# A change to a kernel

A Trainium2 kernel in raw Bass. Each change is traced through the code before it is run; then its result is given, and at the end why.

## The inputs

From the reference program:

~~~python
D_MODEL = 1024
BATCH = 1
SEQ = 128
DEPTH = 1
DEC_BATCH = 1
DEC_SEQ = 2048
PAST_LEN = 256
GRID_W = 64
CHUNK = 128
D_A = 1024
H_A = 4
DH_A = D_A // H_A
D_B = 1024
G_B = 4
DG_B = D_B // G_B
N_IF = 2 * 2 * H_A
N_IN = 5 * D_A + N_IF + 3 * D_B + 2 * D_MODEL
EPS = 1e-6
kernel_name = "hybrid_mlstm_gmlp_diffusion_step"
_drawn_inputs = setup_inputs
def setup_inputs(seed: int = 0) -> dict:
    key = jax.random.key(seed)
    ks = jax.random.split(key, 20)
    nrm = lambda k, shape, s: jax.random.normal(k, shape, jnp.float32) * s
    f_bias = jnp.linspace(3.0, 6.0, H_A, dtype=jnp.float32)
    b_if = jnp.stack([nrm(ks[9], (DEPTH, 2, H_A), 0.1),
                      f_bias + nrm(ks[10], (DEPTH, 2, H_A), 0.1)], axis=2)
    return {
        "x_prompt": nrm(ks[0], (BATCH, SEQ, D_MODEL), 1.0),
        "x_sample": nrm(ks[1], (DEC_BATCH, DEC_SEQ, D_MODEL), 1.0),
        "c": nrm(ks[2], (DEC_BATCH, D_MODEL), 1.0),
        "state_C": nrm(ks[3], (DEC_BATCH, DEPTH, 2, H_A, DH_A, DH_A), 0.5),
        "state_n": nrm(ks[4], (DEC_BATCH, DEPTH, 2, H_A, DH_A), 0.5),
        "state_m": nrm(ks[5], (DEC_BATCH, DEPTH, 2, H_A), 1.0),
        "c_ctx": nrm(ks[6], (D_MODEL,), 1.0),
        "norm_g": 1.0 + nrm(ks[7], (DEPTH, D_MODEL), 0.02),
        "w_ada": nrm(ks[8], (DEPTH, D_MODEL, 3 * D_MODEL), 0.5 * D_MODEL ** -0.5),
        "b_ada": nrm(ks[11], (DEPTH, 3 * D_MODEL), 0.02),
        "w_in": nrm(ks[12], (DEPTH, D_MODEL, N_IN), D_MODEL ** -0.5),
        "b_if": b_if,
        "g_sgu": 1.0 + nrm(ks[13], (DEPTH, D_B), 0.02),
        "w_s": nrm(ks[14], (DEPTH, G_B, CHUNK, CHUNK), CHUNK ** -0.5),
        "b_s": 1.0 + nrm(ks[15], (DEPTH, G_B, CHUNK), 0.1),
        "w_proj_a": nrm(ks[16], (DEPTH, D_A, D_MODEL), D_A ** -0.5),
        "w_proj_b": nrm(ks[17], (DEPTH, D_B, D_MODEL), D_B ** -0.5),
        "w_out": nrm(ks[18], (DEPTH, D_MODEL, D_MODEL), D_MODEL ** -0.5),
        "norm_f": 1.0 + nrm(ks[19], (D_MODEL,), 0.02),
    }
def setup_inputs(seed=0):
    import zlib
    import numpy as np
    out = dict(_drawn_inputs(seed))
    spreads = {}
    factors = {'state_C': 8.0,
     'state_n': 4.378,
     'state_m': 6.591,
     'g_sgu': 8.0,
     'b_s': 4.942,
     'norm_f': 2.84}
    for name, (base, spread) in spreads.items():
        noise = np.random.default_rng([zlib.crc32(name.encode()), seed]).standard_normal(out[name].shape)
        drawn = base * np.exp(spread * noise) if base else spread * noise
        out[name] = __import__('jax').numpy.asarray(drawn.astype(out[name].dtype))
    for name, factor in factors.items():
        out[name] = (out[name] * factor).astype(out[name].dtype)
    return out
~~~

## The kernel

This version passes the check below. Parts that the changes do not touch are left out, as marked.

~~~python
from contextlib import ExitStack
import concourse.bass as bass
from concourse import mybir
F32 = mybir.dt.float32
F32R = mybir.dt.float32r
ALU = mybir.AluOpType
ACT = mybir.ActivationFunctionType
P = 128
D = 1024
KT = D // P
H = 4
DH = D // H
HT = DH // P
N_IF = 2 * 2 * H
CTX = 1
LAT = 16
NC = CTX + LAT
# ... lines 18 to 22 left out
DE = DH + 1
# ... lines 24 to 26 left out
def wait(eng, sem, value):
    if not (isinstance(value, int) and value <= 0):
        eng.wait_ge(sem, value)
passed = []
def wait_alone(eng, sem, value):
    if not isinstance(value, int):
        eng.wait_ge(sem, value)
        eng.sem_inc(passed[-1], 1)
    elif value > 0:
        eng.wait_ge(sem, value)
def build(nc, x_prompt, x_sample, c, state_C, state_n, state_m, c_ctx, norm_g, w_ada, b_ada, w_in, b_if,
# ... lines 38 to 41 left out
    def sem(name, software_dma=False):
        if software_dma:
            return top.enter_context(nc.semaphore(name))
        made = nc.semaphore(name)
        held.append((made, made.__enter__()))
        return held[-1][1]
# ... lines 48 to 50 left out
            def _(pool):
                for _, s in held:
                    pool.sem_clear(s)
        while held:
            held.pop()[0].__exit__(None, None, None)
    def sb(stack, name, shape, dt=F32):
        return stack.enter_context(nc.sbuf_tensor(name, shape, dt))
    def ps(stack, name, shape):
        return stack.enter_context(nc.psum_tensor(name, shape, F32))
    def dram(name, shape):
        return nc.dram_tensor(name, shape, F32, kind="Internal").ap()
    w_in2 = w_in[0]
    qT_d, kT_d, gateA_d, u_d, sga_d, sgb_d, m_d = (
        dram(n, [KT, P, TOK]) for n in
        ("qT_d", "kT_d", "gateA_d", "u_d", "sga_d", "sgb_d", "m_d"))
    v_d = dram("v_d", [TOK, D])
# ... lines 67 to 69 left out
    r_d = dram("r_d", [2 * H, TOK])
    sp_d = dram("sp_d", [2 * H, NC])
    gate_d = dram("gate_d", [2, D])
    with top:
        passed.append(top.enter_context(nc.semaphore("passed")))
        ident = sb(top, "ident", [P, P])
        mask = sb(top, "mask", [P, 2, P])
        modT = sb(top, "modT", [P, 3 * KT, 2])
        modA = sb(top, "modA", [P, KT, 2])
        with ExitStack() as st:
# ... lines 80 to 95 left out
            GRP = 4
# ... lines 97 to 132 left out
                def _(act):
                    act.wait_ge(c_loaded, 64)
                    nc.scalar.activation(csig[:, :, :], cT[:, :, :], ACT.Sigmoid).then_inc(sig_done, 1)
# ... lines 136 to 172 left out
        cols = sb(top, "cols", [P, NC, 6 * H])
        spb = sb(top, "spb", [P, 2 * H, NC])
# ... lines 175 to 177 left out
            ysp = sb(st, "ysp", [P, 2, KT, TOK], F32R)
# ... lines 179 to 199 left out
    hi_done = [sem(f"n_hi_done{s}") for s in range(2)]
    lo_done = [sem(f"n_lo_done{s}") for s in range(2)]
    with ExitStack() as st:
        xt = sb(st, "n_xt", [P, 2, D])
# ... lines 204 to 214 left out
            def _(sp):
                def step(s, n, c, stream, t0):
                    wait_alone(sp, turned[s], n)
                    src = x_prompt[0] if c is None else x_sample[0][bass.ds(c * P, P), :]
                    sp.dma_start(xt[:, s, :], src).then_inc(x_loaded[s], 16)
                chunks(sp, step)
            @block.gpsimd
            def _(pool):
                def step(s, n, c, stream, t0):
                    pool.wait_ge(var_done[s], n + 1)
                    nc.gpsimd.tensor_tensor(ss[:, s, 2:3], ss[:, s, 1:2], ss[:, s, 3:4], ALU.pow).then_inc(rstd_done[s], 1)
                nc.gpsimd.memset(ss[:, :, 3:4], -0.5).then_inc(half_made, 1)
                pool.wait_ge(half_made, 1)
                chunks(pool, step)
            @block.scalar
            def _(act):
                def step(s, n, c, stream, t0):
                    act.wait_ge(x_loaded[s], (n + 1) * 16)
                    nc.scalar.activation(sq[:, :], xt[:, s, :], ACT.Square, accum_out=ss[:, s, 0:1]).then_inc(sq_done[s], 1)
                    act.wait_ge(mod_add[s], n + 1)
                    nc.scalar.activation(hsp[:, 0, :, bass.ds(t0, P)], hx[:, s, :, :], ACT.Copy).then_inc(hi_done[s], 1)
                chunks(act, step)
# ... lines 237 to 255 left out
            def _(pe):
                def step(s, n, c, stream, t0):
                    pe.wait_ge(scaled[s], n + 1)
                    wait(pe, mod_mul[s], n)
                    for k in range(KT):
                        last = nc.tensor.transpose(pt[s][:, k, :], xt[:, s, k * P:(k + 1) * P], ident[:, :])
                    last.then_inc(turned[s], 1)
                chunks(pe, step)
NP = 4
SETS = 2
class Phase:
    def __init__(self, kind, w, cols, outs, gain=None, add=False):
        self.kind, self.w, self.cols, self.outs, self.gain, self.add = kind, w, cols, outs, gain, add
        self.iters = {"if": 1, "nat": H, "mg": KT // (2 * SETS)}.get(kind, KT // SETS)
        blocks = (NC + 1) // 2 if kind == "nat" else NB
        self.last = blocks - 1
# ... lines 272 to 287 left out
    def __init__(self, base, per):
        self.base, self.per = base, per
    def at(self, i, more=0):
        return self.base + more + (self.per * i if self.per else 0)
class Step:
    def __init__(self, e, b, p, done, ready, sig, part, stored):
        self.e, self.b, self.p = e, b, p
        self.done, self.ready, self.sig, self.part, self.stored = done, ready, sig, part, stored
def plan(phases):
    names = ("done", "ready", "sig", "part", "stored")
    base = {n: [0] * NP for n in names}
# ... lines 299 to 304 left out
        per = {n: [sum(adds(n, b) for _, b in ph.steps if b % NP == p) for p in range(NP)] for n in names}
# ... lines 306 to 319 left out
def streamed_products(nc, sem, sb, ps, tag, res, phases):
    planned, stored_total = plan(phases)
    raw_loaded = sem(f"{tag}_raw_loaded")
# ... lines 323 to 328 left out
    part = [sem(f"{tag}_part{p}") for p in range(NP)]
    stored = [sem(f"{tag}_stored{p}", software_dma=True) for p in range(NP)]
    starts_with_if = phases[0].kind == "if"
    with ExitStack() as st:
        raw = sb(st, f"{tag}_raw", [P, KT, 2 * P])
# ... lines 334 to 336 left out
        def walk(eng, body):
            for ph, steps, used in planned:
                if ph.iters == 1:
                    for s in steps:
                        body(ph, s, 0, used)
                else:
                    with eng.Fori(0, ph.iters) as i:
                        for s in steps:
                            body(ph, s, i, used)
# ... lines 346 to 359 left out
        with nc.Block() as block:
            @block.sync
            def _(sp):
                def load(n, columns):
                    wait_alone(sp, w_all_lo, n)
                    for h, src in enumerate(columns):
                        sp.dma_start(raw[:, :, h * P:(h + 1) * P],
                                     src.rearrange("(k p) n -> p k n", p=P)).then_inc(raw_loaded, 16)
# ... lines 368 to 462 left out
            def _(pe):
                def body(ph, s, i, used):
# ... lines 465 to 468 left out
                    for h in range(1 if ph.kind == "if" else 2):
                        if ph.kind == "nat" and 2 * s.b + h >= NC:
                            continue
                        for k in range(KT):
                            for j, (wp, rp) in enumerate(((1, 0), (0, 1), (0, 0))):
# ... lines 474 to 478 left out
                                else:
                                    t0, width = BLOCKS[s.b]
                                    last = nc.tensor.matmul(bank[s.p][h][:, 0:width],
# ... lines 482 to 510 left out
def gate_phase(nc, sem, sb, ps, if_d, b_if, state_m, cols_d, r_d, sp_d, new_m, ident, cols, spb):
    loaded = sem("g_loaded")
# ... lines 513 to 515 left out
    back = sem("g_back")
# ... lines 517 to 519 left out
    with ExitStack() as st:
# ... lines 521 to 529 left out
        bias = sb(st, "g_bias", [H, 2, 2])
# ... lines 531 to 538 left out
        with nc.Block() as block:
            @block.gpsimd
            def _(pool):
                nc.gpsimd.memset(keep[:, :, :, :], 1.0).then_inc(const_rows, 1)
                pool.wait_ge(const_rows, 1)
                nc.gpsimd.memset(keep[:, 0, :, 0:1], 0.0).then_inc(const_rows, 1)
                nc.gpsimd.memset(keep[:, 1, :, P - 1:P], 0.0).then_inc(const_rows, 1)
# ... lines 546 to 569 left out
            def _(pe):
                pe.wait_ge(back, 32)
                for c in range(NC):
                    if c >= 2:
                        pe.wait_ge(taken, c - 1)
                    nc.tensor.transpose(pt[c % 2][:, :], rows[:, c * P:(c + 1) * P],
                                        ident[0:6 * H, 0:6 * H]).then_inc(turned, 1)
# ... lines 577 to 591 left out
            def _(dve):
                dve.wait_ge(const_rows, 3)
                for d in range(2):
# ... lines 595 to 599 left out
                    lat, ctx = slice(CTX * P, TOK), slice(0, CTX * P)
# ... lines 601 to 635 left out
def sgu_phase(nc, sem, sb, ps, vb_d, u_d, w_s, b_s, g_sgu, ident, ysp):
# ... lines 637 to 640 left out
    v_loaded, u_loaded, sq_done, var_done, rstd_done, v_scaled, mixed, mix_read, biased, gated, hi_done, lo_done = (
        two(n) for n in ("v_loaded", "u_loaded", "sq_done", "var_done", "rstd_done", "v_scaled", "mixed",
                         "mix_read", "biased", "gated", "hi_done", "lo_done"))
    with ExitStack() as st:
# ... lines 645 to 648 left out
        vt = sb(st, "s_vt", [P, 2, D])
# ... lines 650 to 652 left out
        yt = sb(st, "s_yt", [P, 2, KT, P])
# ... lines 654 to 660 left out
        with nc.Block() as block:
            @block.sync
            def _(sp):
# ... lines 664 to 668 left out
                def step(s, n, c):
# ... lines 670 to 672 left out
                    sp.dma_start(ut[:, s, :, :], u_d[:, :, bass.ds(c * P, P)].rearrange("k p t -> p k t")
# ... lines 674 to 676 left out
            def _(pool):
                def step(s, n, c):
                    wait_alone(pool, var_done[s], n + 1)
                    nc.gpsimd.tensor_tensor(ss[:, s, 2:3], ss[:, s, 1:2], ss[:, s, 3:4], ALU.pow).then_inc(rstd_done[s], 1)
                nc.gpsimd.memset(ss[:, :, 3:4], -0.5).then_inc(half_made, 1)
                pool.wait_ge(half_made, 1)
                chunks(pool, step)
            @block.scalar
            def _(act):
                def step(s, n, c):
                    act.wait_ge(v_loaded[s], 16 * n + 16)
                    nc.scalar.activation(sq[:, :], vt[:, s, :], ACT.Square, accum_out=ss[:, s, 0:1]).then_inc(sq_done[s], 1)
                    act.wait_ge(rstd_done[s], n + 1)
                    nc.scalar.activation(vt[:, s, :], vt[:, s, :], ACT.Copy, scale=ss[:, s, 2:3]).then_inc(v_scaled[s], 1)
                    act.wait_ge(gated[s], n + 1)
                    nc.scalar.activation(ysp[:, 0, :, bass.ds(c * P, P)], yt[:, s, :, :], ACT.Copy).then_inc(hi_done[s], 1)
                chunks(act, step)
            @block.tensor
            def _(pe):
                pe.wait_ge(const_loaded, 48)
                for g in range(H):
                    last = nc.tensor.transpose(pw[:, g, :], ws[:, g, :], ident[:, :])
                last.then_inc(w_turned, 1)
                pe.wait_ge(w_taken, 1)
                def step(s, n, c):
                    pe.wait_ge(v_scaled[s], n + 1)
                    wait(pe, mix_read[s], n)
                    for k in range(KT):
                        last = nc.tensor.matmul(pm[s][:, k, :], vt[:, s, k * P:(k + 1) * P], wsT[:, k // HT, :],
                                                start=True, stop=True)
                    last.then_inc(mixed[s], 1)
                chunks(pe, step)
            @block.vector
            def _(dve):
                dve.wait_ge(w_turned, 1)
                nc.vector.tensor_copy(wsT[:, :, :], pw[:, :, :]).then_inc(w_taken, 1)
                def step(s, n, c):
                    dve.wait_ge(sq_done[s], n + 1)
                    nc.vector.tensor_scalar(ss[:, s, 1:2], ss[:, s, 0:1], 1.0 / D, EPS, ALU.mult, ALU.add).then_inc(var_done[s], 1)
                    dve.wait_ge(mixed[s], n + 1)
                    wait(dve, lo_done[s], n)
                    for k in range(KT):
                        last = nc.vector.scalar_tensor_tensor(out=yt[:, s, k, :], in0=pm[s][:, k, :], scalar=gcol[:, k:k + 1],
                                                              in1=bsb[:, k // HT, :], op0=ALU.mult, op1=ALU.add)
                    last.then_inc(mix_read[s], 1)
                    dve.wait_ge(mix_read[s], n + 1)
                    dve.wait_ge(u_loaded[s], 16 * n + 16)
                    nc.vector.tensor_tensor(yt[:, s, :, :], yt[:, s, :, :], ut[:, s, :, :], ALU.mult).then_inc(gated[s], 1)
                    dve.wait_ge(hi_done[s], n + 1)
                    nc.vector.tensor_tensor(ysp[:, 1, :, bass.ds(c * P, P)], yt[:, s, :, :],
                                            ysp[:, 0, :, bass.ds(c * P, P)].bitcast(F32), ALU.subtract).then_inc(lo_done[s], 1)
                chunks(dve, step)
def mlstm_phase(nc, sem, sb, ps, qT_d, kT_d, v_d, gate_d, r_d, state_C, state_n, new_C, new_n,
                ident, mask, cols, spb, ysp):
# ... lines 731 to 749 stand in the diff
        kt = sb(st, "m_kt", [P, 2, SL, HT, P])
        vt = sb(st, "m_vt", [P, 2, SL, DE])
        rt = sb(st, "m_rt", [P, 2, SL, P])
        gt = sb(st, "m_gt", [P, 2, HT, P])
        pr = sb(st, "m_pr", [P, 2, P])
# ... lines 755 to 882 stand in the diff
                    elif w.ctx:
                        pe.wait_ge(ctx_c_taken, 2 * w.h + 1)
                    elif d == 0:
                        pe.wait_ge(ctx_c_taken, 2 * w.h + 2)
                        wait(pe, c_updated[1], w.l)
                    else:
                        pe.wait_ge(c_updated[0], w.l + 1)
                    for a in range(HT):
                        if w.ctx:
                            nc.tensor.matmul(pc[:, a, 0:DH], vt[:, d, s, a * P:(a + 1) * P], ke[:, d, :], start=True, stop=True)
                            last = nc.tensor.matmul(pc[:, a, DH:DE], ke[:, d, a * P:(a + 1) * P], vt[:, d, s, DH:DE],
                                                    start=True, stop=True)
                        else:
# ... lines 896 to 927 stand in the diff
                            wait(dve, ctx_stored, 64 * w.h)
                        else:
# ... lines 930 to 1025 stand in the diff
        return [sem(f"o_{name}{s}") for s in range(2)]
    half_made = sem("o_half_made")
    w_loaded, w_hi, w_lo, const_loaded = two("w_loaded"), sem("o_w_hi"), sem("o_w_lo"), sem("o_const")
    m_loaded, x_loaded, m_hi, m_lo, prod, gated, added, sq_done, var_done, rstd_done, out_done = (
        two(n) for n in ("m_loaded", "x_loaded", "m_hi", "m_lo", "prod", "gated", "added", "sq_done",
                         "var_done", "rstd_done", "out_done"))
    stored = [sem(f"o_stored{s}", software_dma=True) for s in range(2)]
    with ExitStack() as st:
        raw = sb(st, "o_raw", [P, 2, D])
        wsp = sb(st, "o_wsp", [P, 2, KT, D], F32R)
        mt = sb(st, "o_mt", [P, 2, KT, P])
        msp = sb(st, "o_msp", [P, 2, 2, KT, P], F32R)
        xt = sb(st, "o_xt", [P, 2, D])
        yt = sb(st, "o_yt", [P, 2, D])
        ot = sb(st, "o_ot", [P, 2, D])
        sq = sb(st, "o_sq", [P, D])
        ss = sb(st, "o_ss", [P, 2, 4])
        gb = sb(st, "o_gb", [P, 2, D])
        nf = sb(st, "o_nf", [P, D])
        pp = [ps(st, f"o_pp{s}", [P, 2, 512]) for s in range(2)]
        def chunks(eng, step):
            step(0, 0, 0, 0, None)
            with eng.Fori(0, LAT // 2) as i:
                step(1, i, 2 * i + 1, 1, 2 * i)
                step(0, i + 1, 2 * i + 2, 1, 2 * i + 1)
        with nc.Block() as block:
            @block.sync
            def _(sp):
                for k in range(KT):
                    if k >= 2:
                        sp.wait_ge(w_lo, k - 1)
                    sp.dma_start(raw[:, k % 2, :], w_out[k * P:(k + 1) * P, :]).then_inc(w_loaded[k % 2], 16)
                sp.dma_start(gb[:, :, :], gate_d.rearrange("(a j) n -> a j n", a=1).broadcast_to([P, 2, D])).then_inc(const_loaded, 16)
                sp.dma_start(nf[:, :], norm_f.rearrange("(a n) -> a n", a=1).broadcast_to([P, D])).then_inc(const_loaded, 16)
                def step(s, n, c, j, lat):
                    wait_alone(sp, m_lo[s], n)
                    sp.dma_start(mt[:, s, :, :], m_d[:, :, bass.ds(c * P, P)].rearrange("k p t -> p k t")).then_inc(m_loaded[s], 16)
                    wait_alone(sp, added[s], n)
                    sp.dma_start(xt[:, s, :], x_prompt[0] if lat is None else x_sample[0][bass.ds(lat * P, P), :]
# ... lines 1065 to 1067 left out
            def _(pool):
                def step(s, n, c, j, lat):
# ... lines 1070 to 1072 left out
                    pool.dma_start(y_prompt[0] if lat is None else y_sample[0][bass.ds(lat * P, P), :], ot[:, s, :]
# ... lines 1074 to 1077 left out
                pool.wait_ge(stored[0], 16 * (LAT // 2 + 1))
                pool.wait_ge(stored[1], 16 * (LAT // 2))
# ... lines 1080 to 1099 left out
            def _(pe):
                pe.wait_ge(w_lo, KT)
                def step(s, n, c, j, lat):
                    pe.wait_ge(m_lo[s], n + 1)
                    wait(pe, gated[s], n)
                    for half in range(2):
                        for k in range(KT):
                            for q, (mp, wp) in enumerate(((1, 0), (0, 1), (0, 0))):
                                last = nc.tensor.matmul(pp[s][:, half, :], msp[:, s, mp, k, :],
# ... lines 1109 to 1151 left out
def kernel(**inputs):
# ... lines 1153 to 1156 left out
    arrays, args = {}, []
    for name in _INS:
        a = _np.ascontiguousarray(inputs[name])
        arrays[f"in_{name}"] = a
        args.append(nc.dram_tensor(f"in_{name}", a.shape, mybir.dt.from_np(a.dtype), kind="ExternalInput").ap())
    for i, shape in enumerate(_OUTS):
        args.append(nc.dram_tensor(f"out_{i}", shape, F32, kind="ExternalOutput").ap())
# ... lines 1164 to 1166 left out
~~~

## The check

Each version is built for the chip and then run in the instruction-level simulator with its race detector on. The run must end, and the outputs must be finite and agree with the reference within bounds. A version can fail by a data race, a semaphore race, a deadlock, NaN or inf, wrong values, a read of memory that it has not written, or a refusal by the build. The simulator fills memory that was never written with NaN and refuses most reads of bytes that still belong to an earlier tile.

## Change 1, to the kernel above

~~~diff
--- before.py
+++ after.py
@@ -731,19 +731,16 @@
     def per(name, n=2):
         return [sem(f"m_{name}{d}") for d in range(n)]
     SL = 3
-    in_loaded = [[sem(f"m_in_loaded{d}{s}") for s in range(SL)] for d in range(2)]
-    g_loaded = per("g_loaded")
-    st_loaded, st_turned, st_taken = sem("m_st_loaded"), sem("m_st_turned"), sem("m_st_taken")
+    kr_loaded, q_loaded, v_loaded, c_done = ([[sem(f"m_{n}{d}{s}") for s in range(SL)] for d in range(2)]
+                                             for n in ("kr_loaded", "q_loaded", "v_loaded", "c_done"))
+    raw_loaded, n_loaded, st_turned, st_taken = per("raw_loaded"), sem("m_n_loaded"), sem("m_st_turned"), sem("m_st_taken")
     ones_made = sem("m_ones")
-    sk_done, s_read, arg_done, e_done, p_done, ke_done = (per(n) for n in (
-        "sk_done", "s_read", "arg_done", "e_done", "p_done", "ke_done"))
-    inter_done, inter_read, intra_done, x_done, den_done, rec_done = (per(n) for n in (
-        "inter_done", "inter_read", "intra_done", "x_done", "den_done", "rec_done"))
-    c_done = [[sem(f"m_c_done{d}{s}") for s in range(SL)] for d in range(2)]
-    neg_done, c_updated, h_done, hT_done, y_done, hi_done, lo_done = (per(n) for n in (
-        "neg_done", "c_updated", "h_done", "hT_done", "y_done", "hi_done", "lo_done"))
+    (g_loaded, sk_done, masked, e_done, p_done, ke_done, inter_done, inter_read, intra_done, x_done, neg_done, den_done,
+     rec_done, c_updated, h_done, hi_done, lo_done) = (per(n) for n in (
+         "g_loaded", "sk_done", "masked", "e_done", "p_done", "ke_done", "inter_done", "inter_read", "intra_done",
+         "x_done", "neg_done", "den_done", "rec_done", "c_updated", "h_done", "hi_done", "lo_done"))
+    hT_done, gated = sem("m_hT_done"), sem("m_gated")
     ctx_c_taken, ctx_stored = sem("m_ctx_c_taken"), sem("m_ctx_stored", software_dma=True)
-    STEPS = NC
     HALF = LAT // 2
     with ExitStack() as st:
         qt = sb(st, "m_qt", [P, 2, SL, HT, P])
@@ -755,128 +752,137 @@
         ke = sb(st, "m_ke", [P, 2, DH])
         it = sb(st, "m_it", [P, 2, DE])
         xt = sb(st, "m_xt", [P, 2, DE])
+        hs = sb(st, "m_hs", [P, 2, DH])
         dn = sb(st, "m_dn", [P, 2, 2])
-        yt = sb(st, "m_yt", [P, 2, HT, P])
         cc = sb(st, "m_cc", [P, HT, DE])
         hst = sb(st, "m_hst", [P, NC, DH])
         C = sb(st, "m_C", [P, 2 * H, HT, DE])
         psk = [ps(st, f"m_psk{d}", [P, 3, P]) for d in range(2)]
-        pin = [ps(st, f"m_pin{d}", [P, DE]) for d in range(2)]
         pnu = [ps(st, f"m_pnu{d}", [P, DE]) for d in range(2)]
+        pin = ps(st, "m_pin", [P, DE])
+        phT = ps(st, "m_phT", [P, 2, HT, P])
         pc = ps(st, "m_pc", [P, 2, 512])
         raw = hst[:, 0:2 * HT, :].rearrange("p (j a) k -> p j a k", a=HT)
-        if True:
-            with nc.Block() as block:
-                @block.sync
-                def _(sp):
-                    with nc.allow_non_contiguous_dma("normalisers"):
-                        for j in range(2 * H):
-                            d, h = j // H, j % H
-                            sp.dma_start(C[:, j, :, DH], state_n[0, 0, d, h].rearrange("(a p) -> p a", p=P)
-                                         ).then_inc(ones_made, 16)
-                    for j in range(2 * H):
-                        if j >= 2:
-                            sp.wait_ge(st_turned, j - 1)
-                        sp.dma_start(raw[:, j % 2, :, :], state_C[0, 0, j // H, j % H].rearrange("(a p) k -> p a k", p=P)
-                                     ).then_inc(in_loaded[0][j % 2], 16)
-                    sp.wait_ge(ones_made, 2 * H * 16)
-                @block.gpsimd
-                def _(pool):
-                    nc.gpsimd.memset(vt[:, :, :, DH:DE], 1.0).then_inc(st_loaded, 1)
-                    wait_alone(pool, st_loaded, 1)
-                @block.tensor
-                def _(pe):
-                    for j in range(2 * H):
-                        pe.wait_ge(in_loaded[0][j % 2], 16 * (j // 2 + 1))
-                        if j >= 2:
-                            pe.wait_ge(st_taken, j - 1)
-                        for a in range(HT):
-                            for b in range(HT):
-                                last = nc.tensor.transpose(pc[:, j % 2, b * DH + a * P:b * DH + (a + 1) * P],
-                                                           raw[:, j % 2, a, b * P:(b + 1) * P], ident[:, :])
-                        last.then_inc(st_turned, 1)
-                @block.vector
-                def _(dve):
-                    for j in range(2 * H):
-                        dve.wait_ge(st_turned, j + 1)
-                        nc.vector.tensor_copy(C[:, j, :, 0:DH], pc[:, j % 2, :].rearrange("p (b v) -> p b v", b=HT)
-                                              ).then_inc(st_taken, 1)
-        def head_walk(eng, ctx_step, lat_pair):
-            with eng.Fori(0, H) as h:
-                ctx_step(h)
-                for half in range(2):
-                    with eng.Fori(half * (HALF // 2), (half + 1) * (HALF // 2)) as i:
-                        lat_pair(h, i, half)
-        class Where:
-            def __init__(self, d, h, i, sub, half):
-                self.d, self.h = d, h
-                if sub is None:
-                    self.s, self.uses, self.n, self.l, self.c = 2, h, h * STEPS, h * LAT, 0
-                    self.f = h * (HALF + d)
-                    self.join, self.ctx = d == 1, True
-                else:
-                    self.s, self.uses = sub, h * HALF + i
-                    self.l = h * LAT + 2 * i + sub
-                    self.n = h * STEPS + 1 + 2 * i + sub
-                    self.c = CTX + 2 * i + sub if d == 0 else NC - 1 - 2 * i - sub
-                    self.join, self.ctx = half == 1, False
-                    self.f = h * (HALF + d) + d + (2 * i + sub - HALF if half else 0)
-        def walk(eng, stages):
-            def ctx_step(h):
-                for f in stages:
-                    for d in range(2):
-                        f(Where(d, h, 0, None, 0))
-            def lat_pair(h, i, half):
-                for sub in range(2):
-                    for f in stages:
-                        for d in range(2):
-                            f(Where(d, h, i, sub, half))
-            head_walk(eng, ctx_step, lat_pair)
         with nc.Block() as block:
             @block.sync
             def _(sp):
-                def load(w):
-                    d, s, c, h = w.d, w.s, w.c, w.h
-                    wait_alone(sp, c_done[d][s], w.uses)
-                    base = [(qt[:, d, s, :, :], qT_d[bass.ds(HT * h, HT), :, bass.ds(c * P, P)].rearrange("a p t -> p a t")),
-                            (kt[:, d, s, :, :], kT_d[bass.ds(HT * h, HT), :, bass.ds(c * P, P)].rearrange("a p t -> p a t")),
-                            (vt[:, d, s, 0:DH], v_d[bass.ds(c * P, P), bass.ds(h * DH, DH)]),
-                            (rt[:, d, s, :], r_d[bass.ds(H * d + h, 1), bass.ds(c * P, P)].broadcast_to([P, P]))]
-                    for dst, src in base:
-                        sp.dma_start(dst, src).then_inc(in_loaded[d][s], 16)
-                    if w.join:
-                        wait_alone(sp, y_done[d], w.f)
-                        sp.dma_start(gt[:, d, :, :], gate_d[bass.ds(HT * h, HT), :, bass.ds(c * P, P)].rearrange("a p t -> p a t")
-                                     ).then_inc(g_loaded[d], 16)
-                walk(sp, [load])
-            def loaded(eng, w):
-                base = 16 * H if w.d == 0 and not w.ctx else 0
-                eng.wait_ge(in_loaded[w.d][w.s], base + 64 * w.uses + 64)
+                with nc.allow_non_contiguous_dma("normalisers"):
+                    for j in range(2 * H):
+                        d, h = j // H, j % H
+                        sp.dma_start(C[:, j, :, DH], state_n[0, 0, d, h].rearrange("(a p) -> p a", p=P)
+                                     ).then_inc(n_loaded, 16)
+                for j in range(2 * H):
+                    if j >= 2:
+                        sp.wait_ge(st_turned, j - 1)
+                    sp.dma_start(raw[:, j % 2, :, :], state_C[0, 0, j // H, j % H].rearrange("(a p) k -> p a k", p=P)
+                                 ).then_inc(raw_loaded[j % 2], 16)
+                sp.wait_ge(n_loaded, 2 * H * 16)
+            @block.gpsimd
+            def _(pool):
+                nc.gpsimd.memset(vt[:, :, :, DH:DE], 1.0).then_inc(ones_made, 1)
+                pool.wait_ge(ones_made, 1)
             @block.tensor
             def _(pe):
-                def front(w):
-                    d, s = w.d, w.s
-                    loaded(pe, w)
+                for j in range(2 * H):
+                    pe.wait_ge(raw_loaded[j % 2], 16 * (j // 2 + 1))
+                    if j >= 2:
+                        pe.wait_ge(st_taken, j - 1)
+                    for a in range(HT):
+                        for b in range(HT):
+                            last = nc.tensor.transpose(pc[:, j % 2, b * DH + a * P:b * DH + (a + 1) * P],
+                                                       raw[:, j % 2, a, b * P:(b + 1) * P], ident[:, :])
+                    last.then_inc(st_turned, 1)
+            @block.vector
+            def _(dve):
+                for j in range(2 * H):
+                    dve.wait_ge(st_turned, j + 1)
+                    nc.vector.tensor_copy(C[:, j, :, 0:DH], pc[:, j % 2, :].rearrange("p (b v) -> p b v", b=HT)
+                                          ).then_inc(st_taken, 1)
+        class Step:
+            def __init__(self, h, j=None, slot=2, pair=0, join=False):
+                self.h, self.ctx, self.join, self.s = h, j is None, join, slot
+                if j is None:
+                    self.uses, self.n, self.l, self.c = h, h * (LAT + 1), h * LAT, (0, 0)
+                    self.f, self.t = (h * HALF, h * (HALF + 1)), h * (HALF + 1)
+                    self.finish = (1,)
+                else:
+                    self.uses, self.n, self.l = h * HALF + pair, h * (LAT + 1) + 1 + j, h * LAT + j
+                    self.c = (j + CTX, NC - 1 - j)
+                    self.f, self.t = (h * HALF + j - HALF, h * (HALF + 1) + 1 + j - HALF), h * (HALF + 1) + 1 + j - HALF
+                    self.finish = (0, 1) if join else ()
+        def latent(h, at, i=0):
+            return Step(h, 2 * i + at, at % 2, i + at // 2, at >= HALF)
+        def walk(eng, turn):
+            with eng.Fori(0, H) as h:
+                ctx = Step(h)
+                turn(None, ctx, None)
+                turn(ctx, latent(h, 0), None)
+                turn(latent(h, 0), latent(h, 1), ctx)
+                with eng.Fori(0, (HALF - 2) // 2) as i:
+                    for j in (1, 2):
+                        turn(latent(h, j, i), latent(h, j + 1, i), None)
+                turn(latent(h, HALF - 1), latent(h, HALF), None)
+                turn(latent(h, HALF), latent(h, HALF + 1), None)
+                with eng.Fori(0, (HALF - 2) // 2) as i:
+                    for j in (HALF + 1, HALF + 2):
+                        turn(latent(h, j, i), latent(h, j + 1, i), latent(h, j - 1, i))
+                turn(latent(h, LAT - 1), None, latent(h, LAT - 2))
+                turn(None, None, latent(h, LAT - 1))
+        def flat(x):
+            return x.rearrange("p a n -> p (a n)")
+        with nc.Block() as block:
+            @block.sync
+            def _(sp):
+                def turn(cur, w, prev):
+                    if w is None:
+                        return
+                    s, h = w.s, w.h
+                    for d in range(2):
+                        c = w.c[d]
+                        wait_alone(sp, c_done[d][s], w.uses)
+                        for dst, src in ((kt, kT_d), (qt, qT_d)):
+                            sp.dma_start(dst[:, d, s, :, :], src[bass.ds(HT * h, HT), :, bass.ds(c * P, P)]
+                                         .rearrange("a p t -> p a t")).then_inc((kr_loaded if dst is kt else q_loaded)[d][s], 16)
+                        sp.dma_start(rt[:, d, s, :], r_d[bass.ds(H * d + h, 1), bass.ds(c * P, P)].broadcast_to([P, P])
+                                     ).then_inc(kr_loaded[d][s], 16)
+                        sp.dma_start(vt[:, d, s, 0:DH], v_d[bass.ds(c * P, P), bass.ds(h * DH, DH)]
+                                     ).then_inc(v_loaded[d][s], 16)
+                    for d in w.finish:
+                        wait_alone(sp, lo_done[d], w.f[d])
+                        sp.dma_start(gt[:, d, :, :], gate_d[bass.ds(HT * h, HT), :, bass.ds(w.c[d] * P, P)]
+                                     .rearrange("a p t -> p a t")).then_inc(g_loaded[d], 16)
+                walk(sp, turn)
+            def col(w, d, q):
+                return cols[:, bass.ds(w.c[d], 1), bass.ds((2 * q + d) * H + w.h, 1)].rearrange("p a b -> p (a b)")
+            def out_tile(w, d, part):
+                return ysp[:, part, bass.ds(HT * w.h, HT), bass.ds(w.c[d] * P, P)]
+            @block.tensor
+            def _(pe):
+                def scores(w, d):
+                    s = w.s
+                    pe.wait_ge(kr_loaded[d][s], 32 * w.uses + 32)
+                    pe.wait_ge(q_loaded[d][s], 16 * w.uses + 16)
                     wait(pe, ke_done[d], w.n)
                     for a in range(HT):
                         nc.tensor.matmul(psk[d][:, 0, :], kt[:, d, s, a, :], qt[:, d, s, a, :], start=(a == 0), stop=(a == HT - 1))
                     for a in range(HT):
                         last = nc.tensor.transpose(psk[d][:, 1 + a, :], kt[:, d, s, a, :], ident[:, :])
                     last.then_inc(sk_done[d], 1)
-                    if not w.ctx:
-                        wait(pe, c_updated[d], w.l)
-                        wait(pe, inter_read[d], w.l)
-                        for a in range(HT):
-                            last = nc.tensor.matmul(pin[d][:, :], qt[:, d, s, a, :],
-                                                    C[:, bass.ds(H * d + w.h, 1), a, :].rearrange("p a n -> p (a n)"),
-                                                    start=(a == 0), stop=(a == HT - 1))
-                        last.then_inc(inter_done[d], 1)
-                def middle(w):
-                    d, s = w.d, w.s
+                def from_state(w, d):
+                    wait(pe, c_updated[d], w.l)
+                    wait(pe, inter_read[1 - d], w.l + d)
+                    for a in range(HT):
+                        last = nc.tensor.matmul(pin[:, :], qt[:, d, w.s, a, :],
+                                                flat(C[:, bass.ds(H * d + w.h, 1), a, :]),
+                                                start=(a == 0), stop=(a == HT - 1))
+                    last.then_inc(inter_done[d], 1)
+                def within(w, d):
+                    pe.wait_ge(v_loaded[d][w.s], 16 * w.uses + 16)
                     pe.wait_ge(p_done[d], w.n + 1)
                     wait(pe, x_done[d], w.n)
-                    wait(pe, y_done[d], w.f)
-                    nc.tensor.matmul(pnu[d][:, :], pr[:, d, :], vt[:, d, s, :], start=True, stop=True).then_inc(intra_done[d], 1)
+                    nc.tensor.matmul(pnu[d][:, :], pr[:, d, :], vt[:, d, w.s, :], start=True, stop=True).then_inc(intra_done[d], 1)
+                def own_state(w, d):
+                    s = w.s
                     pe.wait_ge(ke_done[d], w.n + 1)
                     if w.ctx and d == 0:
                         wait(pe, c_updated[1], w.l)
@@ -896,32 +902,37 @@
                             last = nc.tensor.matmul(pc[:, a, 0:DE], ke[:, d, a * P:(a + 1) * P], vt[:, d, s, :],
                                                     start=True, stop=True)
                     last.then_inc(c_done[d][s], 1)
-                def back(w):
-                    d = w.d
-                    if w.join:
-                        pe.wait_ge(h_done[d], w.n + 1)
-                        for a in range(HT):
-                            last = nc.tensor.transpose(pnu[d][:, a * P:(a + 1) * P], xt[:, d, a * P:(a + 1) * P], ident[:, :])
-                        last.then_inc(hT_done[d], 1)
-                walk(pe, [front, middle, back])
-            def col(w, q):
-                return cols[:, bass.ds(w.c, 1), bass.ds((2 * q + w.d) * H + w.h, 1)].rearrange("p a b -> p (a b)")
+                def turn(cur, nxt, prev):
+                    for d in range(2):
+                        if cur and not cur.ctx:
+                            from_state(cur, d)
+                        if cur:
+                            within(cur, d)
+                    if cur:
+                        own_state(cur, 0)
+                    if prev and prev.finish:
+                        for d in prev.finish:
+                            pe.wait_ge(h_done[d], prev.n + 1)
+                        wait(pe, gated, prev.t)
+                        for d in prev.finish:
+                            for a in range(HT):
+                                last = nc.tensor.transpose(phT[:, d, a, :], hs[:, d, a * P:(a + 1) * P], ident[:, :])
+                        last.then_inc(hT_done, 1)
+                    if nxt:
+                        scores(nxt, 0)
+                    if cur:
+                        own_state(cur, 1)
+                    if nxt:
+                        scores(nxt, 1)
+                walk(pe, turn)
             @block.vector
             def _(dve):
-                def args(w):
-                    d, s = w.d, w.s
-                    loaded(dve, w)
-                    dve.sem_inc(passed[-1], 1)
-                    nc.vector.scalar_tensor_tensor(out=rt[:, d, s, :], in0=rt[:, d, s, :], scalar=col(w, 0), in1=mask[:, d, :],
-                                                   op0=ALU.add, op1=ALU.add).then_inc(arg_done[d], 1)
-                def probs(w):
-                    d = w.d
+                def probs(w, d):
                     dve.wait_ge(sk_done[d], w.n + 1)
                     dve.wait_ge(e_done[d], w.n + 1)
                     wait(dve, intra_done[d], w.n)
                     nc.vector.tensor_tensor(pr[:, d, :], psk[d][:, 0, :], rt[:, d, w.s, :], ALU.mult).then_inc(p_done[d], 1)
-                def update(w):
-                    d = w.d
+                def update(w, d):
                     dve.wait_ge(c_done[d][w.s], w.uses + 1)
                     if w.ctx:
                         if d == 0:
@@ -930,96 +941,120 @@
                             dve.wait_ge(ctx_stored, 64 * w.h + 32)
                         nc.vector.tensor_copy(cc[:, :, :], pc[:, :, 0:DE]).then_inc(ctx_c_taken, 1)
                     else:
-                        dve.wait_ge(inter_done[d], w.l + 1)
                         Cs = C[:, bass.ds(H * d + w.h, 1), :, :].rearrange("p a b n -> p (a b) n")
                         nc.vector.scalar_tensor_tensor(out=Cs, in0=Cs,
-                                                       scalar=spb[:, bass.ds(H * d + w.h, 1), bass.ds(w.c, 1)].rearrange("p a b -> p (a b)"),
+                                                       scalar=flat(spb[:, bass.ds(H * d + w.h, 1), bass.ds(w.c[d], 1)]),
                                                        in1=pc[:, :, 0:DE], op0=ALU.mult, op1=ALU.add).then_inc(c_updated[d], 1)
-                def num(w):
-                    d = w.d
+                def num(w, d):
                     dve.wait_ge(intra_done[d], w.n + 1)
                     if w.ctx:
                         nc.vector.tensor_copy(xt[:, d, :], pnu[d][:, :]).then_inc(x_done[d], 1)
                     else:
                         dve.wait_ge(inter_read[d], w.l + 1)
                         nc.vector.tensor_tensor(xt[:, d, :], pnu[d][:, :], it[:, d, :], ALU.add).then_inc(x_done[d], 1)
-                    dve.wait_ge(x_done[d], w.n + 1)
-                    nc.vector.scalar_tensor_tensor(out=dn[:, d, 1:2], in0=xt[:, d, DH:DE], scalar=-1.0, in1=col(w, 2),
-                                                   op0=ALU.mult, op1=ALU.max).then_inc(neg_done[d], 1)
-                    dve.wait_ge(neg_done[d], w.n + 1)
-                    nc.vector.tensor_tensor(dn[:, d, 0:1], dn[:, d, 1:2], xt[:, d, DH:DE], ALU.max).then_inc(den_done[d], 1)
-                    dve.wait_ge(den_done[d], w.n + 1)
-                    nc.vector.reciprocal(dn[:, d, 1:2], dn[:, d, 0:1]).then_inc(rec_done[d], 1)
-                def out(w):
-                    d = w.d
+                def den(w):
+                    for d in range(2):
+                        wait_alone(dve, x_done[d], w.n + 1)
+                        nc.vector.scalar_tensor_tensor(out=dn[:, d, 1:2], in0=xt[:, d, DH:DE], scalar=-1.0, in1=col(w, d, 2),
+                                                       op0=ALU.mult, op1=ALU.max).then_inc(neg_done[d], 1)
+                    for d in range(2):
+                        dve.wait_ge(neg_done[d], w.n + 1)
+                        nc.vector.tensor_tensor(dn[:, d, 0:1], dn[:, d, 1:2], xt[:, d, DH:DE], ALU.max).then_inc(den_done[d], 1)
+                    for d in range(2):
+                        dve.wait_ge(den_done[d], w.n + 1)
+                        nc.vector.reciprocal(dn[:, d, 1:2], dn[:, d, 0:1]).then_inc(rec_done[d], 1)
+                def out(w, d):
                     dve.wait_ge(rec_done[d], w.n + 1)
-                    mine = hst[:, bass.ds(w.c, 1), :].rearrange("p a n -> p (a n)")
-                    if w.join:
+                    mine = flat(hst[:, bass.ds(w.c[d], 1), :])
+                    if d in w.finish:
                         if w.ctx:
-                            dve.wait_ge(h_done[0], w.h * STEPS + 1)
+                            dve.wait_ge(h_done[0], w.n + 1)
                         else:
-                            dve.wait_ge(h_done[1 - d], w.h * STEPS + 1 + HALF)
-                        nc.vector.scalar_tensor_tensor(out=xt[:, d, 0:DH], in0=xt[:, d, 0:DH], scalar=dn[:, d, 1:2], in1=mine,
+                            dve.wait_ge(h_done[1 - d], w.h * (LAT + 1) + 1 + HALF)
+                        wait(dve, hT_done, w.t)
+                        nc.vector.scalar_tensor_tensor(out=hs[:, d, :], in0=xt[:, d, 0:DH], scalar=dn[:, d, 1:2], in1=mine,
                                                        op0=ALU.mult, op1=ALU.add).then_inc(h_done[d], 1)
                     else:
                         nc.vector.tensor_scalar(mine, xt[:, d, 0:DH], dn[:, d, 1:2], None, ALU.mult).then_inc(h_done[d], 1)
-                def gated(w):
-                    d = w.d
-                    if w.join:
-                        dve.wait_ge(hT_done[d], w.f + 1)
-                        dve.wait_ge(g_loaded[d], 16 * w.f + 16)
-                        wait(dve, lo_done[d], w.f)
-                        nc.vector.tensor_tensor(yt[:, d, :, :], pnu[d][:, 0:DH].rearrange("p (a t) -> p a t", a=HT),
-                                                gt[:, d, :, :], ALU.mult).then_inc(y_done[d], 1)
-                def low(w):
-                    d = w.d
-                    if w.join:
-                        dve.wait_ge(hi_done[d], w.f + 1)
-                        nc.vector.tensor_tensor(ysp[:, 1, bass.ds(HT * w.h, HT), bass.ds(w.c * P, P)], yt[:, d, :, :],
-                                                ysp[:, 0, bass.ds(HT * w.h, HT), bass.ds(w.c * P, P)].bitcast(F32),
-                                                ALU.subtract).then_inc(lo_done[d], 1)
-                walk(dve, [args, probs, update, num, out, gated, low])
+                def gate(w):
+                    dve.wait_ge(hT_done, w.t + 1)
+                    for d in w.finish:
+                        dve.wait_ge(g_loaded[d], 16 * w.f[d] + 16)
+                    ds = slice(w.finish[0], 2)
+                    nc.vector.tensor_tensor(gt[:, ds, :, :], phT[:, ds, :, :], gt[:, ds, :, :], ALU.mult).then_inc(gated, 1)
+                def turn(cur, nxt, prev):
+                    if cur:
+                        num(cur, 0)
+                        num(cur, 1)
+                        den(cur)
+                        update(cur, 0)
+                        out(cur, 0)
+                        out(cur, 1)
+                    if prev and prev.finish:
+                        gate(prev)
+                    if nxt:
+                        probs(nxt, 0)
+                    if cur:
+                        update(cur, 1)
+                    if nxt:
+                        probs(nxt, 1)
+                walk(dve, turn)
             @block.scalar
             def _(act):
-                def exps(w):
-                    d = w.d
-                    act.wait_ge(arg_done[d], w.n + 1)
-                    nc.scalar.activation(rt[:, d, w.s, :], rt[:, d, w.s, :], ACT.Exp).then_inc(e_done[d], 1)
-                def inter(w):
-                    d = w.d
-                    if not w.ctx:
-                        act.wait_ge(inter_done[d], w.l + 1)
-                        wait(act, x_done[d], w.n)
-                        nc.scalar.activation(it[:, d, :], pin[d][:, :], ACT.Copy, scale=col(w, 1)).then_inc(inter_read[d], 1)
-                def keys(w):
-                    d = w.d
+                def weights(w, d):
+                    act.wait_ge(masked[d], w.n + 1)
+                    nc.scalar.activation(rt[:, d, w.s, :], rt[:, d, w.s, :], ACT.Exp, bias=col(w, d, 0)).then_inc(e_done[d], 1)
+                def inter(w, d):
+                    act.wait_ge(inter_done[d], w.l + 1)
+                    wait(act, x_done[d], w.n)
+                    nc.scalar.activation(it[:, d, :], pin[:, :], ACT.Copy, scale=col(w, d, 1)).then_inc(inter_read[d], 1)
+                def keys(w, d):
                     act.wait_ge(p_done[d], w.n + 1)
-                    if w.ctx or w.s == 0:
-                        wait(act, c_done[d][1], w.h * HALF if w.ctx else w.uses)
-                        if not w.ctx:
-                            act.wait_ge(c_done[d][2], w.h + 1)
+                    if w.ctx:
+                        wait(act, c_done[d][1], w.h * HALF)
+                    elif w.s == 0:
+                        wait(act, c_done[d][1], w.uses)
+                        act.wait_ge(c_done[d][2], w.h + 1)
                     else:
                         act.wait_ge(c_done[d][0], w.uses + 1)
                     end = 0 if d else P - 1
                     nc.scalar.activation(ke[:, d, :], psk[d][:, 1:3, :].rearrange("p a t -> p (a t)"), ACT.Copy,
                                          scale=rt[:, d, w.s, end:end + 1]).then_inc(ke_done[d], 1)
-                def high(w):
-                    d = w.d
-                    if w.join:
-                        act.wait_ge(y_done[d], w.f + 1)
-                        nc.scalar.activation(ysp[:, 0, bass.ds(HT * w.h, HT), bass.ds(w.c * P, P)], yt[:, d, :, :],
-                                             ACT.Copy).then_inc(hi_done[d], 1)
-                walk(act, [exps, keys, inter, high])
+                def turn(cur, nxt, prev):
+                    if nxt:
+                        weights(nxt, 0)
+                        weights(nxt, 1)
+                    if cur and not cur.ctx:
+                        inter(cur, 0)
+                        inter(cur, 1)
+                    for d in prev.finish if prev else ():
+                        act.wait_ge(gated, prev.t + 1)
+                        nc.scalar.activation(out_tile(prev, d, 0), gt[:, d, :, :], ACT.Copy).then_inc(hi_done[d], 1)
+                    if nxt:
+                        keys(nxt, 0)
+                        keys(nxt, 1)
+                walk(act, turn)
             @block.gpsimd
             def _(pool):
-                with pool.Fori(0, H) as h:
-                    for d in range(2):
-                        wait_alone(pool, ctx_c_taken, 2 * h + d + 1)
-                        pool.dma_start(new_C[0, 0, d][bass.ds(h, 1)].rearrange("a (v p) k -> p (a v) k", p=P),
-                                       cc[:, :, 0:DH]).then_inc(ctx_stored, 16)
-                        with nc.allow_non_contiguous_dma("normalisers"):
-                            pool.dma_start(new_n[0, 0, d][bass.ds(h, 1)].rearrange("a (v p) -> p (a v)", p=P),
-                                           cc[:, :, DH]).then_inc(ctx_stored, 16)
+                def turn(cur, nxt, prev):
+                    if nxt:
+                        for d in range(2):
+                            wait_alone(pool, kr_loaded[d][nxt.s], 32 * nxt.uses + 32)
+                            nc.gpsimd.tensor_tensor(rt[:, d, nxt.s, :], rt[:, d, nxt.s, :], mask[:, d, :], ALU.add
+                                                    ).then_inc(masked[d], 1)
+                    if cur and cur.ctx:
+                        for d in range(2):
+                            wait_alone(pool, ctx_c_taken, 2 * cur.h + d + 1)
+                            pool.dma_start(new_C[0, 0, d][bass.ds(cur.h, 1)].rearrange("a (v p) k -> p (a v) k", p=P),
+                                           cc[:, :, 0:DH]).then_inc(ctx_stored, 16)
+                            with nc.allow_non_contiguous_dma("normalisers"):
+                                pool.dma_start(new_n[0, 0, d][bass.ds(cur.h, 1)].rearrange("a (v p) -> p (a v)", p=P),
+                                               cc[:, :, DH]).then_inc(ctx_stored, 16)
+                    for d in prev.finish if prev else ():
+                        wait_alone(pool, hi_done[d], prev.f[d] + 1)
+                        nc.gpsimd.tensor_tensor(out_tile(prev, d, 1), gt[:, d, :, :], out_tile(prev, d, 0).bitcast(F32),
+                                                ALU.subtract).then_inc(lo_done[d], 1)
+                walk(pool, turn)
                 pool.wait_ge(ctx_stored, 64 * H)
 def out_phase(nc, sem, sb, ps, m_d, w_out, gate_d, x_prompt, x_sample, norm_f, y_prompt, y_sample):
     def two(name):
~~~

### Trace

1. Hunks in order.
 - Semaphores: `in_loaded` splits into `kr_loaded`, `q_loaded`, `v_loaded`; `raw_loaded`, `n_loaded`, `masked` and single `hT_done`, `gated` are new; `arg_done`, `y_done`, `STEPS` go.
 - Buffers: `hs` [P,2,DH] replaces `yt`; `pin` becomes one bank; `phT` [P,2,HT,P] is new.
 - The state preload is rewritten with the same transposes through `pc`.
 - `Where`/`head_walk` become `Step`, `latent` and `walk`, where a turn gets two steps and, for finishing, a third.
 - Sync: loads for the turn's second step, then `gt` for its `finish` directions.
 - PE: `scores`, `from_state`, `within`, `own_state`, transposes into `phT`.
 - DVE: `den` interleaved over d, `out` into `hs`, `gate` in place in `gt`.
 - ACT: bias in the Exp, `keys`, and the high part from `gt`.
 - Pool: the mask add, the context stores, and the low part.

2. Space. `yt` was 2·2·128·4 = 2048 bytes and `hs` is 2·256·4 = 2048, so SBUF is unchanged. PSUM: `psk` 2 banks, `pnu` 2, `pin` 1 (257 fp32), `phT` 2·2·128·4 = 2048 bytes = 1, `pc` 2. That makes eight, which fits exactly.

3. Operands. Pool's mask add reads `rt` and `mask`, both SBUF, and its subtract reads `gt` and `ysp`, also SBUF; the Trainium skill's PSUM page bars Pool only from PSUM. `gate` has one PSUM input (`phT`) and one SBUF input (`gt`). The Exp's bias and the scale of `inter`'s Copy are [P,1] columns of `cols`. No operand is illegal.

4. Preload. `raw_loaded[j % 2]` is awaited at 16·(j//2+1): 16, 16, 32, 32 and on to 64. Sync waits for `st_turned` ≥ j−1 before reusing a half of `raw`. `n_loaded` reaches 128 and sync waits for it. `ones_made` is 1 and Pool waits for it. `vt`'s ones column is therefore written before the later block.

5. Step numbers with H=4, LAT=16, HALF=8. Context: slot 2, n = 17h. Latent j: slot j%2, uses 8h+j//2, n = 17h+1+j. For j=10, built as `latent(h, 10, 0)`, pair is 5 and uses 8h+5. Directions: d=0 has c=j+1, d=1 has c=16−j. At j=8 they are 9 and 8; `hst[9]` came from d=1 at j=7 and `hst[8]` from d=0 at j=7. `out` waits for `h_done[1 - d]` ≥ 17h+9, which is j=7's own count. This agrees.

6. Does the single `pin` collide between d=0 and d=1? `wait(pe, inter_read[1 - d], w.l + d)`: d=0 waits for d=1's previous read, and d=1 waits for d=0's read of this step. ACT reads only after `inter_done`. Bank ownership alternates.

7. Can `update` overwrite C while `from_state` still reads it, now that the `inter_done` wait is gone? `update` waits for `c_done[d]`, raised by `own_state`, which follows `from_state` on PE; the TensorE page states that matmuls complete in program order. That is sufficient. `hs` is guarded by `wait(dve, hT_done, w.t)`, and `phT` by `wait(pe, gated, prev.t)`.

8. Slot reuse of `rt`: Pool's mask, ACT's Exp, DVE's `probs` and ACT's `keys` chain through `masked`, `e_done`, `p_done` and `ke_done` into `own_state`, so `wait_alone(sp, c_done[d][s], w.uses)` covers all of them. The same chain separates successive `kr_loaded` totals of 32 per use.

9. Early turns, h=0. Turn (None, ctx): the values for `c_done` and `lo_done[1]` are 0. Turn (ctx, L0): Pool masks L0, then stores the context for d=0 and d=1; DVE's copy for d=1 waits for `ctx_stored` 32, which follows from d=0's two stores. Turn (L0, L1, ctx): PE transposes the context's d=1, DVE gates, ACT writes high, Pool writes low, and `lo_done[1]` becomes 1. Sync needs nothing from that to load L1. Progress holds.

10. Middle turns L1 to L7 have no finishing step. In turn (L7, L8, None) sync loads L8, then waits for `lo_done[0]` ≥ f[0] = 0 and `lo_done[1]` ≥ f[1] = 1, which step 9 supplied. `gt` for L8 is loaded.

11. Now `gt`, which has one slot per direction and is held until the low part is written. Turn (L8, L9, None): sync issues L9's k, q, r and v loads, then reaches `wait_alone(sp, lo_done[d], w.f[d])` with d=0, f[0] = 9−8 = 1. Who raises `lo_done[0]` to 1? The context has `finish = (1,)`, so it never touches d=0. The first increment is Pool's subtract for L8.

12. When does Pool reach it? `turn(latent(h, HALF), latent(h, HALF + 1), None)` passes no third step, so L8 finishes only in the next turn, `turn(latent(h, j, i), latent(h, j + 1, i), latent(h, j - 1, i))` with j=9: (L9, L10, L8). Pool's body begins with `if nxt:` and `wait_alone(pool, kr_loaded[d][nxt.s], 32 * nxt.uses + 32)`. For L10, d=0, that is slot 0, uses 5, value 192. The subtract comes last in that body.

13. Who supplies 192? Slot 0 has carried L0, L2, L4, L6 and L8, five uses, 160. The last 32 are L10's `kt` and `rt` DMAs, which sync issues in its turn (L9, L10, L8), behind the wait of step 11. Sync waits for Pool's low part of L8; Pool is parked ahead of it, waiting for L10's loads; those sit behind sync's wait. Does anything bypass this? `wait_alone` with a loop expression always issues `eng.wait_ge`; each queue is taken in its own program order; no other engine increments `lo_done` or `kr_loaded`. The cycle closes, whatever the timing.

14. Would the other engines release it? ACT in that turn begins with `weights(nxt, 0)`, waiting for `masked` for L10, so it stalls too, before `inter` of L9 and before the high part of L8. PE and DVE then stop for want of `inter_read`. Nothing feeds Pool or sync.

15. Is something else met earlier? Steps 2 to 9 found no refusal, conflict or unordered access in the first nine turns. The `h_done` and `hT_done` waits use cumulative totals raised by one engine each. The left-out lines, such as the bodies of `wait`'s callers in other phases, do not belong to this cycle.

16. Weighing. The fault in steps 11 to 13 is certain in the first head, at the first pair of adjacent finishing latent steps, on every schedule. No competing fault is seen before it. The forecast is a hang with sync on `lo_done[0]` ≥ 1 and Pool on `kr_loaded[0][0]` ≥ 192.

Verdict before the run: it deadlocks (chance of passing: 3 in 100).

### Result

The version deadlocked.

~~~text
DeadlockException: Deadlock detected!
simulate(): machine quiescent with 14 timeline(s) still parked — deadlock:
  Core 0: PL waits for SP, SP waits for PL.
  The program has branches, so an instruction said to be still to come may never run.
  Core 0: PL is stuck at I-9735 (EventSemaphore, just before kernel.py:1043): m_kr_loaded00 (Sem218) is 160 and must be >= 192. SP I-7050 (DMACopy, kernel.py:844) adds 16 on each pass of its loop, and SP is stuck in that loop at I-7316; 7 more instructions would add to it.
  Core 0: SP is stuck at I-7316 (EventSemaphore, just before kernel.py:852): m_lo_done0 (Sem119) is 0 and must be >= 1. PL I-9750 (TensorTensor, kernel.py:1055) would add 1, but comes 8 instructions after I-9735, where PL is stuck; 3 more instructions would add to it.
  Core 0: PE is stuck at I-7896 (Matmult, kernel.py:875): m_inter_read0 (Sem105) is 9 and must be >= 10. ACT I-9046 (Activation, kernel.py:1010) adds 1 on each pass of its loop, and ACT is stuck in that loop at I-11850; 7 more instructions would add to it.
  Core 0: DVE is stuck at I-8611 (TensorTensor, kernel.py:954): m_inter_read0 (Sem105) is 9 and must be >= 10. ACT I-9046 (Activation, kernel.py:1010) adds 1 on each pass of its loop, and ACT is stuck in that loop at I-11850; 7 more instruct
~~~

## Trying a fix

Steps 11 to 13 found it: in the message SP (I-7316) needs `m_lo_done0` at 1 but has 0, before it can load L10; PL (I-9735) needs `m_kr_loaded00` at 192 but has 160, before its subtract for L8. PE and DVE trail through `m_inter_read0`.

~~~diff
--- before.py
+++ after.py
@@ -835,9 +835,6 @@
             def _(sp):
                 def turn(cur, w, prev):
-                    if w is None:
-                        return
-                    s, h = w.s, w.h
-                    for d in range(2):
-                        c = w.c[d]
+                    for d in range(2) if w else ():
+                        s, h, c = w.s, w.h, w.c[d]
                         wait_alone(sp, c_done[d][s], w.uses)
                         for dst, src in ((kt, kT_d), (qt, qT_d)):
@@ -848,7 +845,7 @@
                         sp.dma_start(vt[:, d, s, 0:DH], v_d[bass.ds(c * P, P), bass.ds(h * DH, DH)]
                                      ).then_inc(v_loaded[d][s], 16)
-                    for d in w.finish:
-                        wait_alone(sp, lo_done[d], w.f[d])
-                        sp.dma_start(gt[:, d, :, :], gate_d[bass.ds(HT * h, HT), :, bass.ds(w.c[d] * P, P)]
+                    for d in cur.finish if cur else ():
+                        wait_alone(sp, lo_done[d], cur.f[d])
+                        sp.dma_start(gt[:, d, :, :], gate_d[bass.ds(HT * cur.h, HT), :, bass.ds(cur.c[d] * P, P)]
                                      .rearrange("a p t -> p a t")).then_inc(g_loaded[d], 16)
                 walk(sp, turn)
~~~

Each `gt` load moves one turn later, behind the next step's inputs. In (L9, L10, L8), L10's loads precede the wait for L8's low part, so Pool can reach it; L9's gate arrives before `gate` in the next turn. Without the early return, (L15, None, L14) still loads L15's gate. Counts, buffers and the reuse guard stay the same. The remaining risk is a race or wrong value in the later turns, which the hang kept from running. Chance of passing: 86 in 100.

The patched version passed the check.

The run confirms that, with each step's `gt` load moved one turn later, behind the next step's input loads where that turn has any (L15's has none), all four heads finish without a race and within the bounds; the patched version was not run on a chip. The patch cures the fault and keeps the change's turns. It gives up some lead: the gate load starts one turn later. A second `gt` slot per direction would also break the cycle, at 2048 more bytes of SBUF per partition; that was not run, and whether the bytes are free depends on left-out lines.

## Why change 1 failed

The rule is the code's: waits on in-order queues that cannot be satisfied. A load that another engine needs before it can free a buffer must not queue behind the wait for that buffer. In the earlier passing kernel, sync waited for `y_done` instead. DVE raised it on writing `yt`, with no need of a later step's loads.

The Trainium skill's "Debugging Trainium Hangs" names such waits as a cause of hangs, so a chip would hang too (not run).

The trace in hindsight. The forecast was right, and by the real cause. Steps 11 to 13 decided it, and the message bears them out. Step 14 is borne out too: the count of `inter_read` stands at the reads of L0 to L8, and PE and DVE need the one of L9. Step 15's question about an earlier fault is settled: the failing run reached the L8 to L10 turns before parking, and the patched version passed. No deciding step rested on left-out lines.

To carry over. When a pipelining change makes one engine wait for a later step's load before finishing an earlier step, check whether the loading engine's queue holds, ahead of that load, a wait on the earlier step's finish, such as one guarding a single-slot buffer.
